# A change to a kernel

A Trainium2 kernel in Tile. Each change is traced through the code before it is run; then its result is given, and at the end why.

## The inputs

From the reference program:

~~~python
D_MODEL = 1024
BATCH = 1
SEQ = 512
DEPTH = 2
D_MIX = D_MODEL
GLA_HEADS = 4
GLA_DK = 64
GLA_DV = 128
GLA_WIDTH = GLA_HEADS * GLA_DV
GLA_KEY_WIDTH = GLA_HEADS * GLA_DK
GLA_GATE_RANK = 16
GLA_GATE_TEMP = 16.0
GLA_CHUNK = 64
MLA_HEADS = 4
MLA_NOPE = 128
MLA_ROPE = 64
MLA_QK = MLA_NOPE + MLA_ROPE
MLA_DV = 128
MLA_WIDTH = MLA_HEADS * MLA_DV
MLA_Q_RANK = 256
MLA_KV_RANK = 128
ROPE_THETA = 10000.0
Q_BLOCK = 128
EPS = 1e-6
IN_SPLITS = (GLA_KEY_WIDTH, GLA_KEY_WIDTH, GLA_WIDTH, GLA_GATE_RANK, GLA_WIDTH,
             MLA_Q_RANK, MLA_KV_RANK, MLA_ROPE, MLA_WIDTH)
D_IN = sum(IN_SPLITS)
DEPTH_2 = 1
HEAD_DIM = 64
DIL_GROUPS = ((128, 1), (512, 4), (2048, 16))
N_GROUPS = 3
HEADS_PER_GROUP = 4
N_ATTN_HEADS = N_GROUPS * HEADS_PER_GROUP
ATTN_W = N_ATTN_HEADS * HEAD_DIM
ATTN_OUT_W = HEADS_PER_GROUP * HEAD_DIM
BLK = 128
SGU_CHUNK = 128
SGU_GROUPS = 4
SGU_W = 512
SGU_GROUP_W = SGU_W // SGU_GROUPS
N_BRANCH = 2
MEM_LEN = 256
MEM_HEADS = 4
def setup_inputs(seed=0):
    out = dict(first_inputs(seed))
    for name, value in second_inputs(seed + 1).items():
        if name != "x":
            out[name + "_2"] = value
    return out
def setup_inputs(seed=0):
    import zlib
    import numpy as np
    out = dict(_drawn_inputs(seed))
    spreads = {}
    factors = {'b_gla_gate': 8.0,
     'gla_norm_g': 4.099,
     'mla_q_norm_g': 8.0,
     'mla_kv_norm_g': 8.0,
     'q_head_g': 8.0,
     'k_head_g': 8.0,
     'g_mix_2': 6.139,
     'b_gate_2': 3.853,
     'g_sgu_2': 8.0,
     'g_cross_2': 8.0,
     'g_mem_2': 8.0,
     'g_ffn_2': 11.857}
    for name, (base, spread) in spreads.items():
        noise = np.random.default_rng([zlib.crc32(name.encode()), seed]).standard_normal(out[name].shape)
        drawn = base * np.exp(spread * noise) if base else spread * noise
        out[name] = __import__('jax').numpy.asarray(drawn.astype(out[name].dtype))
    for name, factor in factors.items():
        out[name] = (out[name] * factor).astype(out[name].dtype)
    return out
~~~

## The kernel

This version passes the check below. Parts that the changes do not touch are left out, as marked.

~~~python
import math
from contextlib import ExitStack
import numpy as np
import concourse.bass as bass
import concourse.tile as tile
from concourse import mybir
from concourse._compat import with_exitstack
F32 = mybir.dt.float32
F32R = mybir.dt.float32r
I32 = mybir.dt.int32
AF = mybir.ActivationFunctionType
ALU = mybir.AluOpType
AX = mybir.AxisListType.X
PSUM = bass.MemoryType.PSUM
P = 128
T = 512
NT = T // P
D = 1024
KD = D // P
DEPTH = 2
EPS = 1e-6
NEG = -1.0e30
GLA_H, GLA_DK, GLA_DV, CH = 4, 64, 128, 64
MLA_H, NOPE, ROPE, MLA_DV = 4, 128, 64, 128
QK = NOPE + ROPE
Q_RANK, KV_RANK, LR = 256, 128, 16
A_W = Q_RANK + KV_RANK + ROPE + LR
GROUPS = ((128, 1), (512, 4), (2048, 16))
ATTN_W = 768
SGU_W = 512
MEM = 256
D_FF = 2816
FH = 11
UNIT = 2048
GC = {}
# ... lines 36 to 40 left out
N_GC = _c
ROW_W = Q_RANK + KV_RANK + 2 * QK
TWO_PI = 2.0 * math.pi
def _pi_parts():
    parts, rest = [], TWO_PI
    for bits in (5, 8, 8):
        e = math.floor(math.log2(rest))
        q = 2.0 ** (e - bits + 1)
        v = math.floor(rest / q) * q
        parts.append(v)
        rest -= v
    parts.append(float(np.float32(rest)))
    return parts
class Weights:
    def __init__(self, k, wts, sizes):
        self.k, self.wts, self.sizes = k, wts, sizes
        self.off = [0]
        for s in sizes:
            self.off.append(self.off[-1] + P * s)
        self.done = {}
        self.n = 0
        self.used = 0
    def ahead(self, upto):
        k, nc = self.k, self.k.nc
        while self.n <= min(upto, len(self.sizes) - 1):
            i, s = self.n, self.sizes[self.n]
            src = self.wts[self.off[i]:self.off[i + 1]].rearrange("(p c) -> p c", p=P)
            hi = k.whi.tile([P, UNIT], F32R, tag="whi", name=f"whi{i}")
            lo = k.wlo.tile([P, UNIT], F32R, tag="wlo", name=f"wlo{i}")
            h = (s // 2 + 7) // 8 * 8
            for a, b in ((0, h), (h, s)):
                raw = k.wraw.tile([P, UNIT // 2], F32, tag="wraw", name=f"wraw{i}_{a}")
# ... lines 73 to 80 left out
    def get(self, n, cols, ahead=1):
        self.ahead(self.used + n - 1 + ahead)
        out = []
        for i in range(self.used, self.used + n):
            hi, lo = self.done.pop(i)
            s = self.sizes[i]
            out.append(tuple(t[:, :s].rearrange("p (k c) -> p k c", c=cols) for t in (hi, lo)))
        self.used += n
        return out
class Fill:
    def __init__(self):
        self.g, self.due, self.n = [], [], 0
    def add(self, gen):
        self.g.append(gen)
    def later(self, d, fn):
        self.due.append((self.n + d, fn))
    def __call__(self, n=1):
# ... lines 98 to 109 left out
    def flush(self):
        while self.g or self.due:
            self()
class Layer:
    def __init__(self):
        self.fill = Fill()
        self.rqs, self.gexp, self.state = [], {}, None
        self.o, self.th, self.parts, self.ready, self.lat = {}, {}, {}, set(), {}
        self.scored = False
        self.oz = []
class K:
    def __init__(self, ctx, tc, I, out, sizes):
        self.ctx, self.tc, self.nc, self.I, self.out = ctx, tc, tc.nc, I, out
        pool = lambda n, b, **kw: ctx.enter_context(tc.tile_pool(name=n, bufs=b, **kw))
# ... lines 124 to 131 left out
        self.smp = pool("sm", 32)
        self.ps = {"z": pool("psz", 2, space=PSUM), "tr": pool("pst", 2, space=PSUM),
                   "s": pool("pss", 3, space=PSUM), "o": pool("pso", 1, space=PSUM)}
        self.W = Weights(self, I["wts"], sizes)
        self.uid = 0
    def name(self, p):
        self.uid += 1
        return f"{p}{self.uid}"
    def psum(self, kind, shape=(P, T)):
        return self.ps[kind].tile(list(shape), F32, tag=kind, name=self.name("ps" + kind))
    def ubig(self, shape=(P, 4, T), dt=F32):
        return self.up.tile(list(shape), dt, tag="u", name=self.name("u"))
    def big(self, shape=(P, 4, T), dt=F32):
        return self.bigp.tile(list(shape), dt, tag="big", name=self.name("big"))
    def t2(self, shape=(P, T), dt=F32):
        return self.t2p.tile(list(shape), dt, tag="t2", name=self.name("t2_"))
    def t1(self, shape=(P, 256), dt=F32):
        return self.t1p.tile(list(shape), dt, tag="t1", name=self.name("t1_"))
    def sm(self, n):
        return self.smp.tile([P, n], F32, tag="sm", name=self.name("sm"))
    def const(self, name, shape, src, dt=F32, eng=None):
        t = self.cst.tile(list(shape), dt, name=name)
        (eng or self.nc.gpsimd).dma_start(t[:], src)
        return t
    def mm3(self, out, lhsT, rhs, start, stop):
        mm = self.nc.tensor.matmul
        mm(out, lhsT[0], rhs[0], start=start, stop=False)
        mm(out, lhsT[0], rhs[1], start=False, stop=False)
        mm(out, lhsT[1], rhs[0], start=False, stop=stop)
    def split(self, hi, lo, src):
        self.nc.scalar.copy(hi, src)
        self.nc.vector.tensor_tensor(lo, src, hi.bitcast(F32), ALU.subtract)
    def transpose(self, out, in_, n=P):
        self.nc.tensor.transpose(out, in_, self.ident[0:n, 0:n])
    def rsqrt(self, out, a):
        n = a.shape[1]
        self.nc.gpsimd.tensor_tensor(out, a, self.mhalf[:, 0:n], ALU.pow)
    def rows(self, l):
        self.row = self.lay.tile([P, ROW_W], F32, name=f"rows{l}", tag="rows")
        self.nc.gpsimd.dma_start(self.row[:], self.I["rows"][l:l + 1, :].partition_broadcast(P))
        self.wgu = self.lay.tile([LR + 1, 256], F32, name=f"wgu{l}", tag="wgu")
        self.nc.gpsimd.dma_start(self.wgu[:], self.I["wgu"][l])
    def constants(self):
        nc, I, cst = self.nc, self.I, self.cst
        self.mhalf = cst.tile([P, 8], F32, name="mhalf")
        nc.vector.memset(self.mhalf[:], -0.5)
        nc.scalar.activation(self.sm(8)[:], self.mhalf[:], AF.Exp)
        x = [self.big(), self.big()]
        self.x = [x[k // 4][:, k % 4, :] for k in range(KD)]
        for k in range(KD):
            (nc.gpsimd if k else nc.sync).dma_start(self.x[k], self.xsrc[k * P:(k + 1) * P, :])
            if k == 5:
                self.rows(0)
            if k == 0:
                self.gcol = self.const("gcol", [P, N_GC], I["gcol"], eng=nc.sync)
        c = self.const("c128", [P, 5 * P + 2 + 32], I["c128"])
        self.ident = c[:, 0:P]
        self.u_cum = c[:, P:2 * P]
        self.u_suf = c[:, 2 * P:3 * P]
        self.cmask = c[:, 3 * P:4 * P]
        self.ones = c[:, 4 * P:5 * P]
        self.chi = c[:, 5 * P:5 * P + 2]
        self.ifr = c[:, 5 * P + 2:5 * P + 34]
        self.amask = self.const("amask", [P, P], I["amask"], I32)
        self.posi = self.const("posi", [P, NT], I["pos"], I32)
        self.bg05 = cst.tile([P, 16], F32, name="bg05")
        nc.vector.tensor_scalar(self.bg05[:], self.gcol[:, GC["bgate"]:GC["bgate"] + 16], 0.5,
                                None, ALU.mult)
    def rope_tables(self):
        nc, cst = self.nc, self.cst
        posf = self.sm(NT)
        nc.vector.tensor_copy(posf[:], self.posi[:])
        self.cos = self.lay.tile([P, NT, ROPE], F32, name="cos")
        self.sin = self.lay.tile([P, NT, ROPE], F32, name="sin")
        ang = self.t2([P, NT, 32])
        for t in range(NT):
            nc.vector.tensor_scalar(ang[:, t, :], self.ifr, posf[:, t:t + 1], None, ALU.mult)
        magic = 1.5 * 2.0 ** 23
        for dst, turn, shift in ((self.sin, 0.0, 0.0), (self.cos, 0.25, 0.5 * math.pi)):
            kk = self.t2([P, NT, 32])
            r = self.t2([P, NT, 32])
            nc.vector.tensor_scalar(kk[:], ang[:], 1.0 / TWO_PI, turn, ALU.mult, ALU.add)
            nc.vector.tensor_scalar(kk[:], kk[:], magic, None, ALU.add)
            nc.vector.tensor_scalar(kk[:], kk[:], -magic, None, ALU.add)
            src = ang
            for part in _pi_parts():
                nc.vector.scalar_tensor_tensor(r[:], kk[:], -part, src[:], ALU.mult, ALU.add)
                src = r
            lim = 3.1415925
            nc.vector.tensor_scalar(r[:], r[:], shift, lim, ALU.add, ALU.min)
            nc.vector.tensor_scalar(r[:], r[:], -lim, None, ALU.max)
            nc.scalar.activation(dst[:, :, 32:ROPE], r[:], AF.Sin)
            nc.vector.tensor_scalar(dst[:, :, 0:32], dst[:, :, 32:ROPE],
                                    1.0 if dst is self.cos else -1.0, None, ALU.mult)
    def load_x(self, src, tiles, eng):
        out = [tiles[k // 4][:, k % 4, :] for k in range(KD)]
        for k in range(KD):
            eng.dma_start(out[k], src[k * P:(k + 1) * P, :])
        return out
    def new_u(self):
        self.uh = [self.ubig(dt=F32R), self.ubig(dt=F32R)]
        self.ul = [self.ubig(dt=F32R), self.ubig(dt=F32R)]
        self.sq = self.t2()
    def u_chunk(self, k, x, gain):
        nc = self.nc
        if k == 0:
            self.new_u()
        g = self.gcol[:, GC[gain] + k:GC[gain] + k + 1]
        hi, lo = self.uh[k // 4][:, k % 4, :], self.ul[k // 4][:, k % 4, :]
        nc.scalar.activation(hi, x, AF.Identity, scale=g)
# ... lines 242 to 248 left out
    def u(self, k, cols):
        return (self.uh[k // 4][:, k % 4, cols], self.ul[k // 4][:, k % 4, cols])
    def r_cols(self, sq=None, nt=NT):
        nc = self.nc
        sq = self.sq if sq is None else sq
        ps = self.psum("tr")
        for t in range(nt):
            nc.tensor.matmul(ps[:, t:t + 1], sq[:, t * P:(t + 1) * P], self.ones[:, 0:1],
                             start=True, stop=True)
        a, r = self.sm(nt), self.sm(nt)
        nc.vector.tensor_scalar(a[:], ps[:, 0:nt], 1.0 / D, EPS, ALU.mult, ALU.add)
        self.rsqrt(r[:], a[:])
        return a, r
    def r_bcast(self, r, dst, nt=NT):
        nc = self.nc
        ps = self.psum("s")
        for t in range(nt):
            nc.tensor.matmul(ps[:, t * P:(t + 1) * P], r[:, t:t + 1].to_broadcast([P, P]),
                             self.ident, start=True, stop=True)
        nc.scalar.copy(dst, ps[:, 0:nt * P])
    def tok_proj(self, t_cols, units, n):
        z = self.psum("z")
        k = 0
        for hi, lo in units:
            for j in range(hi.shape[1]):
                self.mm3(z[:, 0:n], self.u(k, t_cols), (hi[:, j, :], lo[:, j, :]),
                         k == 0, k == KD - 1)
                k += 1
        return z
    def first_proj(self, n, gain):
        x = self.x
        zs = [self.psum(kind) for kind in "ssso"]
# ... lines 281 to 291 left out
        return zs
    def feat_proj(self, unit, cols, rhs, n=T, kind="z"):
        z = self.psum(kind)
        hi, lo = unit
        nk = len(rhs)
        for j in range(nk):
            self.mm3(z[:, 0:n], (hi[:, j, cols], lo[:, j, cols]), rhs[j], j == 0, j == nk - 1)
        return z
    def to_feat(self, src, dsth, dstl, t, gain=None):
        n = dsth.shape[1]
        ps = self.psum("tr", (P, 4, P))
        for c in range(n):
            self.transpose(ps[:, c, :], src[:, c * P:(c + 1) * P])
        ts = slice(t * P, (t + 1) * P)
        hi, lo = dsth[:, :, ts], dstl[:, :, ts]
        if gain is None:
            self.split(hi, lo, ps[:, 0:n, :])
        else:
            self.nc.scalar.activation(hi, ps[:, 0:n, :], AF.Identity, scale=gain)
            self.nc.vector.scalar_tensor_tensor(lo, ps[:, 0:n, :], gain, hi.bitcast(F32),
                                                ALU.mult, ALU.subtract)
    def post_a(self, L, t, z):
# ... lines 314 to 327 left out
        L.lat[t] = lr, z, rc
    def post_b(self, L, t):
        nc = self.nc
        lr, z, rc = L.lat[t]
        cn = self.t2()
        nc.vector.scalar_tensor_tensor(cn[:, 0:256], z[:, 0:256], rc[:, 0:1], L.g_q,
                                       ALU.mult, ALU.mult)
        nc.vector.scalar_tensor_tensor(cn[:, 256:384], z[:, 256:384], rc[:, 1:2], L.g_kv,
                                       ALU.mult, ALU.mult)
        L.lat[t] = lr, cn
    def post_c(self, L, t):
        nc = self.nc
        lr, cn = L.lat.pop(t)
        pst = self.psum("tr")
        self.transpose(pst[0:LR, 0:P], lr[:])
        nc.vector.tensor_copy(L.lrT[0:LR, t * P:(t + 1) * P], pst[0:LR, 0:P])
        self.to_feat(cn, L.ch, L.cl, t)
    def decays(self, L):
        nc = self.nc
        ex = self.big([P, NT, 256])
        for t in range(NT):
            ps = self.psum("s")
            nc.tensor.matmul(ps[:, 0:256], L.lrT[:, t * P:(t + 1) * P], L.wgu[:],
                             start=True, stop=True)
            nc.vector.tensor_scalar(L.la[:, t, :], ps[:, 0:256], 0.0, None, ALU.min)
            nc.vector.scalar_tensor_tensor(ex[:, t, :], L.la[:, t, :], 2.0, ps[:, 0:256],
                                           ALU.mult, ALU.subtract)
            nc.scalar.activation(ex[:, t, :], ex[:, t, :], AF.Exp)
        nc.scalar.activation(ex[:], ex[:], AF.Ln, bias=1.0)
        nc.vector.tensor_tensor(L.la[:], L.la[:], ex[:], ALU.subtract)
    def chunk_decays(self, L):
        nc = self.nc
        ps = self.psum("s", (P, 2, 2 * NT))
        for t in range(NT):
            for c in range(2):
                nc.tensor.matmul(ps[:, c, 2 * t:2 * t + 2], L.la[:, t, c * P:(c + 1) * P],
                                 self.chi, start=True, stop=True)
        L.dec = self.lay.tile([P, 2, 2 * NT], F32, tag="dec", name=self.name("dec"))
        nc.scalar.activation(L.dec[:], ps[:], AF.Exp)
    def queries(self, L, wq, t):
        nc = self.nc
        ts = slice(t * P, (t + 1) * P)
        qn, qp = self.t2((P, 4, P)), self.t1((P, 4, ROPE))
        sq_ = self.sm(4)
        junk = self.t1((P, QK))
        for b in range(2):
            z = self.psum("s")
            for k in range(2):
                bs = slice(b * 384, b * 384 + 384)
                self.mm3(z[:, 0:384], (L.ch[:, k, ts], L.cl[:, k, ts]),
                         (wq[0][:, k, bs], wq[1][:, k, bs]), k == 0, k == 1)
            zv = z[:, 0:384].rearrange("p (h d) -> p h d", h=2)
            hs = slice(2 * b, 2 * b + 2)
            nc.vector.tensor_tensor(qp[:, hs, :], zv[:, :, NOPE:QK],
                                    L.gqk[:, None, NOPE:QK].to_broadcast([P, 2, ROPE]), ALU.mult)
            nc.vector.tensor_tensor(qn[:, hs, :], zv[:, :, 0:NOPE],
                                    L.gqk[:, None, 0:NOPE].to_broadcast([P, 2, NOPE]), ALU.mult)
            for i in range(2):
                nc.scalar.activation(junk[:], zv[:, i, :], AF.Square,
                                     accum_out=sq_[:, 2 * b + i:2 * b + i + 1])
        nc.vector.tensor_scalar(sq_[:], sq_[:], QK * EPS, None, ALU.add)
        rs = self.lay.tile([P, 4], F32, tag="rqs", name=self.name("rqs"), bufs=4)
        self.rsqrt(rs[:], sq_[:])
        L.rqs.append(rs)
        qr = self.t1((P, 4, ROPE))
        self.rope(nc.gpsimd, qr, qp, slice(t, t + 1), 4)
        def nope():
            pq = self.psum("tr", (P, 4, P))
            for h in range(4):
                self.transpose(pq[:, h, :], qn[:, h, :])
            nc.scalar.copy(L.qT[:, :, ts], pq[:])
        def roped():
            pr = self.psum("tr", (P, 4, P))
            for b in range(2):
                self.transpose(pr[:, b, :], qr[:, 2 * b:2 * b + 2, :].rearrange("p h d -> p (h d)"))
            nc.scalar.copy(L.rT[:, 0:2, ts], pr[:, 0:2, :])
        L.fill.later(1, nope)
        L.fill.later(2, roped)
    def keys(self, L, wkv, t):
        nc = self.nc
# ... lines 408 to 411 left out
        for b in range(2):
            z = self.psum("s")
            self.mm3(z[:], (L.ch[:, 2, ts], L.cl[:, 2, ts]),
                     (wkv[0][:, b, :], wkv[1][:, b, :]), True, True)
            zv = z.rearrange("p (h d) -> p h d", h=2)
            sq = self.t1((P, 2, P))
# ... lines 418 to 427 left out
        def scaled():
            for b in range(2):
                nc.vector.tensor_tensor(kn[:, 2 * b:2 * b + 2, :], zk[b][:, :, 0:NOPE],
                                        rk[:, 2 * b:2 * b + 2, None].to_broadcast([P, 2, NOPE]),
                                        ALU.mult)
        def turn():
            pk = self.psum("tr", (P, 4, P))
            for h in range(4):
                self.transpose(pk[:, h, :], kn[:, h, :])
            nc.vector.tensor_copy(L.kT[:, :, ts], pk[:])
            pr = self.psum("tr", (P, 4, P))
            for b in range(2):
                self.transpose(pr[:, b, :], kr[:, 2 * b:2 * b + 2, :].rearrange("p h d -> p (h d)"))
            nc.scalar.copy(L.rT[:, 2:4, ts], pr[:, 0:2, :])
        L.fill.later(1, scaled)
        L.fill.later(2, turn)
    def gla_decay(self, L, t):
        nc = self.nc
        psb = self.psum("s")
        nc.tensor.matmul(psb[:, 0:256], self.u_cum, L.la[:, t, :], start=True, stop=True)
        nc.tensor.matmul(psb[:, 256:512], self.u_suf, L.la[:, t, :], start=True, stop=True)
        e = self.lay.tile([P, 3, 256], F32, tag="gexp", name=self.name("gexp"))
        nc.scalar.activation(e[:, 0, :], psb[:, 0:256], AF.Exp)
        nc.scalar.activation(e[:, 1, :], psb[:, 0:256], AF.Exp, scale=-1.0)
        nc.scalar.activation(e[:, 2, :], psb[:, 256:512], AF.Exp)
        L.gexp[t] = e
    def gla_qk(self, L, t, z):
        nc = self.nc
        e, r = L.gexp.pop(t), L.r
        q_ = self.t2()
        ke = self.lay.tile([P, 256], F32, tag="ke", name=self.name("ke"), bufs=2)
        nc.vector.scalar_tensor_tensor(q_[:, 0:256], z[:, 0:256], L.r8[:, t:t + 1], e[:, 0, :],
                                       ALU.mult, ALU.mult)
        nc.vector.scalar_tensor_tensor(q_[:, 256:512], z[:, 256:512], r[:, t:t + 1], e[:, 1, :],
                                       ALU.mult, ALU.mult)
        nc.vector.scalar_tensor_tensor(ke[:], z[:, 256:512], r[:, t:t + 1], e[:, 2, :],
                                       ALU.mult, ALU.mult)
        L.fill.later(1, lambda: self.gla_turn(L, t, q_, ke))
    def gla_turn(self, L, t, q_, ke):
        nc = self.nc
        pst = self.psum("tr", (P, 4, P))
        for c in range(4):
            self.transpose(pst[:, c, :], q_[:, c * P:(c + 1) * P])
        qkT = self.lay.tile([P, 4, P], F32, tag="qkT", name=self.name("qkT"), bufs=2)
        nc.scalar.copy(qkT[:], pst[:])
        st = [L.state, None]
        last = t == NT - 1
        pus = [self.psum("tr", (P, 2, P)) for _ in range(1 if last else 2)]
        for i in range(2):
            for c, pu in enumerate(pus):
                cs = slice(CH * c, CH * c + CH)
                for par in range(2):
                    h = 2 * i + par
                    nc.tensor.matmul(pu[64 * par:64 * par + 64, i, :],
                                     ke[cs, h * 64:(h + 1) * 64], L.v[cs, t, h * P:(h + 1) * P],
                                     start=True, stop=True)
        for c, pu in enumerate(pus):
            n = 2 * t + c
            new = self.lay.tile([P, 2, P], F32, tag="state", name=self.name("st"), bufs=3)
            if L.state is None:
                nc.vector.tensor_copy(new[:], pu[:])
            else:
                for pr in range(2):
                    nc.vector.scalar_tensor_tensor(new[:, pr, :], L.state[:, pr, :],
                                                   L.dec[:, pr, n:n + 1], pu[:, pr, :],
                                                   ALU.mult, ALU.add)
            L.state = new
            if c == 0:
                st[1] = new
        L.fill.later(1, lambda: self.gla_scores(L, t, qkT, st))
    def gla_scores(self, L, t, qkT, st):
        nc = self.nc
        pas = [self.psum("s", (P, 4, P)) for _ in range(2)]
        for i in range(2):
            for par in range(2):
                b = slice(64 * par, 64 * par + 64)
                nc.tensor.matmul(pas[par][:, i, :], qkT[b, 2 + i, :], qkT[b, i, :],
                                 start=True, stop=True)
        for par in range(2):
            nc.vector.copy_predicated(self.AT[:, par::2, :],
                                      self.amask[:, None, :].to_broadcast([P, 2, P]),
                                      pas[par][:, 0:2, :])
        L.fill.later(1, lambda: self.gla_out(L, t, qkT, st))
    def gla_out(self, L, t, qkT, st):
        nc = self.nc
        po = [self.psum("s", (P, 4, P)), self.psum("s", (P, 4, P))]
        css = [slice(CH * c, CH * c + CH) for c in range(2)]
        for i in range(2):
            for par in range(2):
# ... lines 517 to 526 left out
        og = self.lay.tile([P, 4, P], F32, tag="o", name=self.name("og"), bufs=4)
# ... lines 528 to 533 left out
        def normed():
            for par in range(2):
                nc.vector.tensor_tensor(og[:, par::2, :], po[par][:, 0:2, :],
                                        r4[:, 2 * par:2 * par + 2, None].to_broadcast([P, 2, P]),
                                        ALU.mult)
            L.o["g", t] = og
            self.gated(L, "g", t)
# ... lines 541 to 566 left out
    def mla_turn(self, L, t, h, p):
        nc = self.nc
        pt = self.psum("tr", (P, 4, P))
        for j in range(t + 1):
            self.transpose(pt[:, j, :], p[:, j * P:(j + 1) * P])
        pT = self.t2((P, 4, P))
        if h % 2:
            nc.vector.tensor_copy(pT[:, 0:t + 1, :], pt[:, 0:t + 1, :])
        else:
            nc.scalar.copy(pT[:, 0:t + 1, :], pt[:, 0:t + 1, :])
        return pT
    def mla_values(self, L, t, h, pT, den):
# ... lines 579 to 581 left out
        for j in range(t + 1):
            nc.tensor.matmul(L.po[:, h, :], pT[:, j, :], L.vm[:, j, h * P:(h + 1) * P],
                             start=j == 0, stop=j == t)
        if h == MLA_H - 1:
            rd = self.sm(4)
            nc.vector.reciprocal(rd[:], den[:])
            om = self.lay.tile([P, 4, P], F32, tag="o", name=self.name("om"), bufs=4)
# ... lines 589 to 592 left out
    def attention(self, L):
        its = [(t, hp) for t in range(NT) for hp in range(2)]
        p, pT = {}, {}
        for i in range(len(its) + 2):
# ... lines 597 to 607 left out
            if i == len(its) - 1:
                L.scored = True
                L.parts["m"] = self.big(dt=F32R), self.big(dt=F32R)
                for t in range(NT):
                    self.to_out(L, "m", t)
            L.fill()
    def gate(self, L, kind, t, z):
        nc = self.nc
        th = self.t2()
        nc.scalar.activation(th[:], z[:], AF.Tanh, scale=L.rh[:, t:t + 1])
        nc.vector.scalar_tensor_tensor(th[:], th[:], 1.0, z[:], ALU.add, ALU.mult)
        L.th[kind, t] = th
        self.gated(L, kind, t)
    def gated(self, L, kind, t):
        if (kind, t) not in L.th or (kind, t) not in L.o:
            return
        o = L.o[kind, t].rearrange("p h v -> p (h v)")
        self.nc.vector.scalar_tensor_tensor(o, o, L.rh[:, t:t + 1], L.th.pop((kind, t))[:],
                                            ALU.mult, ALU.mult)
        L.ready.add((kind, t))
        self.to_out(L, kind, t)
    def to_out(self, L, kind, t):
        if (kind, t) not in L.ready or (kind == "m" and not L.scored):
            return
        if kind not in L.parts:
            L.parts[kind] = self.big(dt=F32R), self.big(dt=F32R)
        oh, ol = L.parts[kind]
        L.ready.discard((kind, t))
        o = L.o.pop((kind, t)).rearrange("p h v -> p (h v)")
        L.fill.later(1, lambda: self.to_feat(o, oh, ol, t, L.gain[kind]))
    def tok_fill(self, n, evac, before=None):
        units = self.W.get(2, n)
        for t in range(NT):
            if before is not None:
                before(t)
            z = self.psum("z")
            for half, (hi, lo) in enumerate(units):
                for j in range(4):
                    k = 4 * half + j
                    self.mm3(z[:, 0:n], self.u(k, slice(t * P, (t + 1) * P)),
                             (hi[:, j, :], lo[:, j, :]), k == 0, k == KD - 1)
                if half:
                    evac(t, z)
                yield
    def out_fill(self, L):
        (unit,) = self.W.get(1, T)
        oh, ol = L.parts["g"]
        for m in range(4):
            z = self.psum("zzss"[m])
            cols = slice(m * P, (m + 1) * P)
            for j in range(4):
                self.mm3(z[:], (unit[0][:, j, cols], unit[1][:, j, cols]),
                         (oh[:, j, :], ol[:, j, :]), j == 0, False)
            L.oz.append(z)
            yield
    def layer(self, l):
        nc, W = self.nc, self.W
        L = Layer()
# ... lines 666 to 668 left out
        row, L.wgu = self.row, self.wgu
        L.g_q, L.g_kv = row[:, 0:256], row[:, 256:384]
        gq, gk = row[:, 384:576], row[:, 576:768]
        L.gain = {"g": self.gcol[:, GC["gla"] + l:GC["gla"] + l + 1], "m": None}
        L.ch, L.cl = self.big([P, 3, T], F32R), self.big([P, 3, T], F32R)
        L.kpe = self.lay.tile([P, NT, ROPE], F32, tag="kpe", name=self.name("kpe"))
        L.kpr = self.lay.tile([P, NT, ROPE], F32, tag="kpr", name=self.name("kpr"))
        L.la = self.lay.tile([P, NT, 256], F32, tag="la", name=self.name("la"))
        L.lrT = self.t2([LR + 1, T])
        nc.vector.memset(L.lrT[:], 1.0)
        L.skp = self.sm(NT)
        fill = L.fill
        def roots():
            a, L.r = self.r_cols()
            L.ea = self.sm(NT)
            nc.vector.tensor_scalar(L.ea[:], a[:], EPS, None, ALU.mult)
        vfill = self.tok_fill(T, lambda t, z: nc.scalar.mul(L.v[:, t, :], z[:], L.r[:, t:t + 1]))
        if l == 0:
            zs = self.first_proj(A_W, "n0")
            roots()
            for t in range(NT):
                self.post_a(L, t, zs[t])
            self.rope_tables()
            L.v = self.big()
            fill.add(vfill)
            fill(2)
            for t in range(NT):
                self.post_b(L, t)
                if t:
                    fill()
                    self.post_c(L, t - 1)
            fill()
            self.post_c(L, NT - 1)
        else:
            units = W.get(2, A_W)
            chunks = [(hi[:, j, :], lo[:, j, :]) for hi, lo in units for j in range(4)]
            zs = [self.psum(kind) for kind in "ssso"]
            def latent(t, ks):
                for k in ks:
                    self.mm3(zs[t][:, 0:A_W], self.u(k, tsl[t]), chunks[k], k == 0, k == KD - 1)
# ... lines 709 to 730 left out
        L.r8, L.rh = self.sm(NT), self.sm(NT)
        nc.vector.tensor_scalar(L.r8[:], L.r[:], GLA_DK ** -0.5, None, ALU.mult)
        nc.vector.tensor_scalar(L.rh[:], L.r[:], 0.5, None, ALU.mult)
        L.gqk = self.lay.tile([P, QK], F32, name=f"gqk{l}", tag="gqk")
        nc.vector.tensor_tensor(L.gqk[:, 0:NOPE], gq[:, 0:NOPE], gk[:, 0:NOPE], ALU.mult)
        nc.vector.tensor_copy(L.gqk[:, NOPE:QK], gq[:, NOPE:QK])
        L.qT, L.rT = self.big(), self.big()
# ... lines 738 to 741 left out
        nc.gpsimd.tensor_tensor(kg[:], L.kpe[:], gk[:, None, NOPE:QK].to_broadcast([P, NT, ROPE]),
                                ALU.mult)
        self.rope(nc.gpsimd, L.kpr, kg, slice(0, NT), NT)
        fill()
        for t in range(1, NT):
            self.queries(L, wq, t)
            fill()
        L.kT, L.vm = self.big(), self.big()
        (wkv,) = W.get(1, T, ahead=0)
        self.chunk_decays(L)
        fill.add(self.tok_fill(T, lambda t, z: self.gla_qk(L, t, z),
                               lambda t: self.gla_decay(L, t)))
        fill.add(self.tok_fill(T, lambda t, z: self.gate(L, "g", t, z)))
        fill.add(self.tok_fill(T, lambda t, z: self.gate(L, "m", t, z)))
        for t in range(NT):
            self.keys(L, wkv, t)
            fill(4 if t == NT - 1 else 1)
        self.attention(L)
        self.output(L, ("n1", "mix")[l], l)
    def output(self, L, gain, l):
        nc, W, fill = self.nc, self.W, L.fill
        xn = self.dram.tile([D, T], F32, name=f"x{l}")
        xs = {}
        def load(k):
            if k < KD:
                xs[k] = self.t2()
                nc.sync.dma_start(xs[k][:], self.xsrc[k * P:(k + 1) * P, :])
        def done(k, z):
            self.add_x(xs[k][:], z)
            self.u_chunk(k, xs[k][:], gain)
            nc.sync.dma_start(xn[k * P:(k + 1) * P, :], xs[k][:])
            load(k + 2)
# ... lines 774 to 776 left out
        load(1)
        (oh, ol), (ph, pl) = L.parts["g"], L.parts["m"]
        (unit,) = W.get(1, T)
        for m in range(4):
# ... lines 781 to 786 left out
        units = W.get(2, T)
        rhs = [(x[:, j, :], y[:, j, :]) for x, y in ((oh, ol), (ph, pl)) for j in range(4)]
        for m in range(4):
            cols = slice(m * P, (m + 1) * P)
# ... lines 791 to 797 left out
    def add_x(self, x, z):
        self.nc.vector.tensor_tensor(x, z[:], x, ALU.add)
    def rope(self, eng, dst, src, ts, n):
        a = self.t1((P, n, ROPE))
        h = ROPE // 2
        cc, sn = (x[:, ts, :].to_broadcast([P, n, ROPE]) for x in (self.cos, self.sin))
        eng.tensor_tensor(a[:], src[:], cc, ALU.mult)
        eng.tensor_tensor(dst[:, :, 0:h], src[:, :, h:ROPE], sn[:, :, 0:h], ALU.mult)
        eng.tensor_tensor(dst[:, :, h:ROPE], src[:, :, 0:h], sn[:, :, h:ROPE], ALU.mult)
        eng.tensor_tensor(dst[:], dst[:], a[:], ALU.add)
    def memory(self):
        nc = self.nc
        mh, ml = self.big([P, KD, MEM], F32R), self.big([P, KD, MEM], F32R)
        sq = self.mxp.tile([P, MEM], F32, name="sqmem")
# ... lines 812 to 824 left out
    def feat_fill(self, cols, rhs, evac):
        (unit,) = self.W.get(1, cols)
        for c in range(cols // P):
            z = self.psum("z")
            cs = slice(c * P, (c + 1) * P)
            for k in range(KD):
                self.mm3(z[:], (unit[0][:, k, cs], unit[1][:, k, cs]), rhs[k],
                         k == 0, k == KD - 1)
                if k == KD // 2 - 1:
                    yield
            evac(c, z)
            yield
# ... lines 837 to 850 left out
    def mixer(self, scope):
        nc, W, tc = self.nc, self.W, self.tc
        self.mxp = scope.enter_context(tc.tile_pool(name="mxp", bufs=1))
        self.bigp = scope.enter_context(tc.tile_pool(name="bigm", bufs=6))
        att_scope = ExitStack()
        self.att = att_scope.enter_context(tc.tile_pool(name="att", bufs=1))
# ... lines 857 to 862 left out
        gsg = self.mxp.tile([P, T], F32, name="gsg")
        nc.gpsimd.dma_start(gsg[:], self.I["gsgu"].partition_broadcast(P))
        wsT = self.mxp.tile([P, 4, P], F32, name="wsT")
# ... lines 866 to 872 left out
        mx = self.att.tile([P, 12, 4], F32, tag="mx", name="mx", bufs=1)
        va = []
        for g in range(3):
# ... lines 876 to 878 left out
            for j in range(4):
# ... lines 880 to 884 left out
                elif R is None:
                    R = self.mxp.tile([P, T], F32, name="Rmix")
# ... lines 887 to 899 left out
            vt = self.att.tile([P, NT, 4, 64], F32, tag=f"va{g}", name=f"va{g}", bufs=1)
# ... lines 901 to 907 left out
            for t in range(NT):
# ... lines 909 to 918 left out
                for par in range(2):
                    if g == 0:
                        S = S1[t // 2][:, t % 2, par::2, 256 - n:256]
                        bias = tb1[:, par::2, 256 - n:256]
                    else:
                        S = S23[g - 1][:, t, par::2, :]
# ... lines 925 to 928 left out
        fill = Fill()
# ... lines 930 to 935 left out
        den = self.att.tile([P, 12, 4], F32, tag="den", name="den", bufs=1)
        sel = self.att.tile([4, 4, 64], F32, tag="sel", name="sel", bufs=1)
# ... lines 938 to 949 left out
        def probs(g, t, h):
            return S1[t // 2][:, t % 2, h, :] if g == 0 else S23[g - 1][:, t, h, :]
        def exps(i):
            if i < len(parts):
                hp, g, bl = parts[i]
                for t, off, _, _ in bl:
                    if off == (0 if g or t else P):
                        for h in (2 * hp, 2 * hp + 1):
                            S = probs(g, t, h)[:, off:]
                            nc.scalar.activation(S, S, AF.Exp, bias=nM[:, 4 * min(g, 1) + t, h:h + 1],
                                                 accum_out=den[:, 4 * g + t, h:h + 1])
        def turn(i):
            hp, g, bl = parts[i]
            out = []
            for h in (2 * hp, 2 * hp + 1):
                pt = self.psum("tr", (P, 4, P))
                for j, (t, off, _, _) in enumerate(bl):
                    self.transpose(pt[:, j, :], probs(g, t, h)[:, off:off + P])
                pT = self.t2((P, 4, P))
                nc.vector.tensor_copy(pT[:, 0:len(bl), :], pt[:, 0:len(bl), :])
                out.append(pT)
            return out
# ... lines 972 to 999 left out
        br = br_scope.enter_context(tc.tile_pool(name="br", bufs=1))
        ysh = br.tile([P, 4, T], F32R, name="ysh")
        ysl = br.tile([P, 4, T], F32R, name="ysl")
        th = {}
        def gates(m):
            def evac(i, z):
                th[m, i] = self.t2()
                nc.vector.tensor_tensor(th[m, i][:], z[:], R[:], ALU.mult)
            return evac
# ... lines 1009 to 1015 left out
        def normed(t):
            junk, ss, rv = self.t2(), self.sm(1), self.sm(1)
            v = ysb[:, t, :]
            nc.scalar.activation(junk[:], v, AF.Square, accum_out=ss[:])
            nc.vector.tensor_scalar(ss[:], ss[:], 1.0 / SGU_W, EPS, ALU.mult, ALU.add)
            self.rsqrt(rv[:], ss[:])
            fill.later(1, lambda: nc.vector.scalar_tensor_tensor(v, v, rv[:], gsg[:],
                                                                 ALU.mult, ALU.mult))
            fill.later(2, lambda: mixed(t))
        def mixed(t):
            pm = self.psum("s", (P, 4, P))
            for g in range(4):
                nc.tensor.matmul(pm[:, g, :], wsT[:, g, :], ysb[:, t, g * P:(g + 1) * P],
                                 start=True, stop=True)
            for g in range(4):
                gs = slice(g * P, (g + 1) * P)
                nc.vector.scalar_tensor_tensor(ysb[:, t, gs], pm[:, g, :],
                                               self.gcol[:, bs + g:bs + g + 1],
                                               zu[:, t, gs], ALU.add, ALU.mult)
            fill.later(1, lambda: self.to_feat(ysb[:, t, :], ysh, ysl, t))
# ... lines 1036 to 1076 left out
    def maxima(self, mx, fill):
        nc = self.nc
        tsl = [slice(t * P, (t + 1) * P) for t in range(NT)]
        M = self.t2()
# ... lines 1081 to 1091 left out
        ps = self.psum("s")
# ... lines 1093 to 1097 left out
        self.nM = self.att.tile([P, 8, 4], F32, tag="nM", name="nM", bufs=1)
        nc.vector.tensor_scalar(self.nM[:], psv[:, 0:8, :], -1.0, None, ALU.mult)
    def spread(self, den, sel, oT, yh, yl, fill):
        nc = self.nc
        nc.vector.tensor_tensor(den[:, 4:8, :], den[:, 4:8, :], den[:, 8:12, :], ALU.add)
        M = self.t2()
# ... lines 1104 to 1120 left out
    def cross(self):
# ... lines 1122 to 1126 left out
        R = self.t1()
# ... lines 1128 to 1132 left out
        fill = Fill()
        def mem_k(hp):
            (unit,) = W.get(1, 256)
            for b in range(2):
                z = self.feat_proj(unit, slice(b * P, (b + 1) * P), rhs, MEM)
                nc.vector.tensor_tensor(mkT[:, 2 * hp + b, :], z[:, 0:MEM], R[:], ALU.mult)
                yield
# ... lines 1140 to 1152 left out
        PT = [self.big([P, 2, 2, T]), self.big([P, 2, 2, T])]
# ... lines 1154 to 1169 left out
        def turn(hp, t, p):
            pt = self.psum("tr", (P, 2, 2, P))
            for b in range(2):
                for m in range(2):
                    self.transpose(pt[:, b, m, :], p[:, b, m * P:(m + 1) * P])
            if t % 2:
                nc.vector.tensor_copy(PT[hp][:, :, :, tsl[t]], pt[:])
            else:
                nc.scalar.copy(PT[hp][:, :, :, tsl[t]], pt[:])
# ... lines 1179 to 1205 left out
    def ffn(self, scope):
        nc, W = self.nc, self.W
        self.bigp = scope.enter_context(self.tc.tile_pool(name="bigf", bufs=6))
        fp = scope.enter_context(self.tc.tile_pool(name="ffn", bufs=1))
        tsl = [slice(t * P, (t + 1) * P) for t in range(NT)]
        rhs = [self.u(k, slice(0, T)) for k in range(KD)]
        R = None
        for half in range(2):
            ah = [self.big(dt=F32R) for _ in range(3)]
            al = [self.big(dt=F32R) for _ in range(3)]
            for f in range(FH):
# ... lines 1217 to 1221 left out
                if first:
                    _, r = self.r_cols()
                    zu = self.feat_proj(unit, slice(P, 2 * P), rhs)
                    R, Rh = fp.tile([P, T], F32, name="Rf"), fp.tile([P, T], F32, name="Rh")
# ... lines 1226 to 1245 left out
        ss = fp.tile([P, 2, NT], F32, name="ssf")
        def finish(n, t, z):
            nc.vector.tensor_tensor(y[n][:, t, :], z[:], y[n][:, t, :], ALU.add)
            junk = self.t2()
            nc.scalar.activation(junk[:], y[n][:, t, :], AF.Square, accum_out=ss[:, n, t:t + 1])
# ... lines 1251 to 1284 left out
    def run(self):
        tc, nc = self.tc, self.nc
        self.xsrc = self.I["xT"]
        with ExitStack() as scope:
            self.lay = scope.enter_context(tc.tile_pool(name="lay", bufs=1))
            self.bigp = scope.enter_context(tc.tile_pool(name="bigl", bufs=7))
            self.constants()
            self.AT = self.lay.tile([P, 4, P], F32, name="AT")
# ... lines 1293 to 1295 left out
        res = self.ctx.enter_context(tc.tile_pool(name="res", bufs=1))
        x = [res.tile([P, 4, T], F32, name=f"x{i}") for i in range(2)]
# ... lines 1298 to 1302 left out
def tile_body(ctx: ExitStack, tc: tile.TileContext, I, out, sizes):
    K(ctx, tc, I, out, sizes).run()
def _kpack(w, rows, cols):
    w = w[rows][:, cols]
    k = w.shape[0] // P
    return w.reshape(k, P, -1).transpose(1, 0, 2).reshape(P, -1)
def _units(I):
    U = []
    r_ = lambda a, b: slice(a * P, b * P)
    for l in range(DEPTH):
        w = I["w_in"][l]
        a_cols = np.r_[1552:2000, 1024:1040]
        two = lambda c: [_kpack(w, r_(0, 4), c), _kpack(w, r_(4, 8), c)]
        U += two(a_cols)
        U += two(slice(512, 1024))
# ... lines 1318 to 1335 left out
    for mp in range(KD // 2):
        for m in (2 * mp, 2 * mp + 1):
            cols = np.r_[gl + m * P:gl + m * P + P, gl + D + m * P:gl + D + m * P + P]
            U.append(_kpack(w, slice(None), cols))
        c = slice(mp * 256, mp * 256 + 256)
        U.append(np.concatenate([_kpack(wa, slice(None), c), _kpack(ws, slice(None), c)], 1))
    for mp in range(4):
        U.append(_kpack(I["w_out_2"][0], slice(None), slice(mp * 256, mp * 256 + 256)))
# ... lines 1344 to 1351 left out
    for half in range(2):
        for f in range(half * FH, half * FH + FH):
            cols = np.r_[f * P:f * P + P, D_FF + f * P:D_FF + f * P + P]
            U.append(_kpack(gu, slice(None), cols))
        if half == 0:
# ... lines 1357 to 1362 left out
def _slopes():
    n = 12
    pow2 = lambda m: [(2.0 ** (-8.0 / m)) ** (i + 1) for i in range(m)]
    c = 2 ** int(math.floor(math.log2(n)))
    s = pow2(c) + pow2(2 * c)[0::2][:n - c]
    return np.array(sorted(s, reverse=True), dtype=np.float32).reshape(3, 4)
def _shape_constants():
    i = np.arange(P)
    same = (i[:, None] // CH) == (i[None, :] // CH)
    cum = np.where(same & (i[:, None] <= i[None, :]), 1.0 / 16.0, 0.0)
    suf = np.where(same & (i[:, None] > i[None, :]), 1.0 / 16.0, 0.0)
    cmask = np.where(i[None, :] <= i[:, None], 0.0, NEG)
    chi = np.where((i[:, None] // CH) == np.arange(2)[None, :], 1.0 / 16.0, 0.0)
    ifr = np.float32(10000.0) ** (-np.arange(0, ROPE, 2, dtype=np.float32) / np.float32(ROPE))
    c128 = np.concatenate([np.eye(P), cum, suf, cmask, np.ones((P, P)), chi,
                           np.broadcast_to(ifr, (P, 32))], 1).astype(np.float32)
    amask = (same & (i[:, None] <= i[None, :])).astype(np.int32)
    sl = _slopes()
    steps = (i[:, None] + P) - np.arange(2 * P)[None, :]
    ok = (steps >= 0) & (steps <= P)
    b1 = np.stack([np.where(ok, -sl[0, h] * (steps * 1).astype(np.float32), NEG) for h in range(4)], 1)
    d = i[:, None] - i[None, :]
    b2 = np.stack([np.where(d >= 0, -sl[1, h] * (d * 4).astype(np.float32), NEG) for h in range(4)], 1)
    ok3 = (d >= 0) & (d % 4 == 0)
    b3 = np.stack([np.where(ok3, -sl[2, h] * (d * 4).astype(np.float32), NEG) for h in range(4)], 1)
    tb = np.concatenate([b.reshape(P, -1) for b in (b1, b2, b3)], 1).astype(np.float32)
    return c128, amask, tb
def _layout(I):
    col = lambda v: np.asarray(v).reshape(-1, P).T
    c128, amask, tb = _shape_constants()
    units = _units(I)
    A = {
        "wts": np.concatenate([np.ascontiguousarray(u).reshape(-1) for u in units]),
        "xT": I["x"][0].T,
        "memT": I["mem_2"][0].T,
        "pos": I["positions"].reshape(NT, P).T,
        "gcol": np.concatenate([col(I["norm_g"][0]), col(I["norm_g"][1]), col(I["g_mix_2"]),
                                col(I["g_cross_2"]), col(I["g_mem_2"]), col(I["g_ffn_2"]),
                                col(I["b_gate_2"]), I["b_sgu_spatial_2"][0].T, I["gla_norm_g"].T], 1),
        "rows": np.concatenate([I["mla_q_norm_g"], I["mla_kv_norm_g"], I["q_head_g"],
                                I["k_head_g"]], 1),
        "wgu": np.concatenate([I["w_gla_gate_up"], I["b_gla_gate"][:, None, :]], 1),
        "gsgu": I["g_sgu_2"],
        "gfin": I["g_final_2"][None],
        "wsT": I["w_sgu_spatial_2"][0].transpose(2, 0, 1),
        "c128": c128, "amask": amask, "tb": tb,
    }
    return {k: np.ascontiguousarray(v) for k, v in A.items()}, [u.shape[1] for u in units]
def build(A, sizes):
    import concourse.bacc as bacc
    nc = bacc.Bacc("TRN2", target_bir_lowering=False, num_devices=1)
    I = {k: nc.dram_tensor(k, v.shape, mybir.dt.from_np(v.dtype), kind="ExternalInput").ap()
         for k, v in A.items()}
    out = nc.dram_tensor("out_0_dram", (T, D), F32, kind="ExternalOutput").ap()
    with tile.TileContext(nc) as tc:
        tile_body(tc, I, out, sizes)
    return nc
def kernel(**inputs):
    from concourse.bass_utils import run_bass_kernel_spmd
    A, sizes = _layout({k: np.asarray(v) for k, v in inputs.items()})
    nc = build(A, sizes)
    r = run_bass_kernel_spmd(nc, [A], core_ids=[0])
    return np.asarray(r.results[0]["out_0_dram"])[None]
~~~

## The check

Each version is built for the chip and then run in the instruction-level simulator with its race detector on. The run must end, and the outputs must be finite and agree with the reference within bounds. A version can fail by a data race, a semaphore race, a deadlock, NaN or inf, wrong values, a read of memory that it has not written, or a refusal by the build. The simulator fills memory that was never written with NaN and refuses most reads of bytes that still belong to an earlier tile. Tile gives a tile its slot at its first write; tiles of one tag take their slots in the order in which the code first writes them, while other ready work may be reordered; a deadlock over slots is found when the kernel is built.

## Change 1, to the kernel above

~~~diff
--- before.py
+++ after.py
@@ -184,14 +184,13 @@
                 self.rows(0)
             if k == 0:
                 self.gcol = self.const("gcol", [P, N_GC], I["gcol"], eng=nc.sync)
-        c = self.const("c128", [P, 5 * P + 2 + 32], I["c128"])
+        c = self.const("c128", [P, 5 * P + 32], I["c128"])
         self.ident = c[:, 0:P]
         self.u_cum = c[:, P:2 * P]
         self.u_suf = c[:, 2 * P:3 * P]
         self.cmask = c[:, 3 * P:4 * P]
         self.ones = c[:, 4 * P:5 * P]
-        self.chi = c[:, 5 * P:5 * P + 2]
-        self.ifr = c[:, 5 * P + 2:5 * P + 34]
+        self.ifr = c[:, 5 * P:5 * P + 32]
         self.amask = self.const("amask", [P, P], I["amask"], I32)
         self.posi = self.const("posi", [P, NT], I["pos"], I32)
         self.bg05 = cst.tile([P, 16], F32, name="bg05")
@@ -355,15 +354,6 @@
             nc.scalar.activation(ex[:, t, :], ex[:, t, :], AF.Exp)
         nc.scalar.activation(ex[:], ex[:], AF.Ln, bias=1.0)
         nc.vector.tensor_tensor(L.la[:], L.la[:], ex[:], ALU.subtract)
-    def chunk_decays(self, L):
-        nc = self.nc
-        ps = self.psum("s", (P, 2, 2 * NT))
-        for t in range(NT):
-            for c in range(2):
-                nc.tensor.matmul(ps[:, c, 2 * t:2 * t + 2], L.la[:, t, c * P:(c + 1) * P],
-                                 self.chi, start=True, stop=True)
-        L.dec = self.lay.tile([P, 2, 2 * NT], F32, tag="dec", name=self.name("dec"))
-        nc.scalar.activation(L.dec[:], ps[:], AF.Exp)
     def queries(self, L, wq, t):
         nc = self.nc
         ts = slice(t * P, (t + 1) * P)
@@ -454,6 +444,10 @@
     def gla_qk(self, L, t, z):
         nc = self.nc
         e, r = L.gexp.pop(t), L.r
+        pd = self.psum("tr", (P, 2, P))
+        for pr in range(2):
+            self.transpose(pd[:, pr, :], e[:, 0, pr * P:(pr + 1) * P])
+        nc.vector.tensor_copy(L.dec[:, :, 2 * t:2 * t + 2], pd[:, :, CH - 1::CH])
         q_ = self.t2()
         ke = self.lay.tile([P, 256], F32, tag="ke", name=self.name("ke"), bufs=2)
         nc.vector.scalar_tensor_tensor(q_[:, 0:256], z[:, 0:256], L.r8[:, t:t + 1], e[:, 0, :],
@@ -634,7 +628,7 @@
         oh, ol = L.parts[kind]
         L.ready.discard((kind, t))
         o = L.o.pop((kind, t)).rearrange("p h v -> p (h v)")
-        L.fill.later(1, lambda: self.to_feat(o, oh, ol, t, L.gain[kind]))
+        L.fill.later(2, lambda: self.to_feat(o, oh, ol, t, L.gain[kind]))
     def tok_fill(self, n, evac, before=None):
         units = self.W.get(2, n)
         for t in range(NT):
@@ -691,7 +685,7 @@
             self.rope_tables()
             L.v = self.big()
             fill.add(vfill)
-            fill(2)
+            fill()
             for t in range(NT):
                 self.post_b(L, t)
                 if t:
@@ -748,7 +742,7 @@
             fill()
         L.kT, L.vm = self.big(), self.big()
         (wkv,) = W.get(1, T, ahead=0)
-        self.chunk_decays(L)
+        L.dec = self.lay.tile([P, 2, 2 * NT], F32, tag="dec", name=self.name("dec"))
         fill.add(self.tok_fill(T, lambda t, z: self.gla_qk(L, t, z),
                                lambda t: self.gla_decay(L, t)))
         fill.add(self.tok_fill(T, lambda t, z: self.gate(L, "g", t, z)))
@@ -1372,9 +1366,8 @@
     cum = np.where(same & (i[:, None] <= i[None, :]), 1.0 / 16.0, 0.0)
     suf = np.where(same & (i[:, None] > i[None, :]), 1.0 / 16.0, 0.0)
     cmask = np.where(i[None, :] <= i[:, None], 0.0, NEG)
-    chi = np.where((i[:, None] // CH) == np.arange(2)[None, :], 1.0 / 16.0, 0.0)
     ifr = np.float32(10000.0) ** (-np.arange(0, ROPE, 2, dtype=np.float32) / np.float32(ROPE))
-    c128 = np.concatenate([np.eye(P), cum, suf, cmask, np.ones((P, P)), chi,
+    c128 = np.concatenate([np.eye(P), cum, suf, cmask, np.ones((P, P)),
                            np.broadcast_to(ifr, (P, 32))], 1).astype(np.float32)
     amask = (same & (i[:, None] <= i[None, :])).astype(np.int32)
     sl = _slopes()
~~~

### Trace

1. The diff, hunk by hunk.
 - `constants`: the `c128` tile shrinks from 674 to 672 columns, `self.chi` goes, and `self.ifr` moves to 640:672.
 - `chunk_decays`: removed, with its "s" PSUM tile, its 8 matmuls, its Exp and its "dec" allocation.
 - `gla_qk`: a new PSUM tile `pd` of tag "tr", shape (128, 2, 128), two transposes of `e[:, 0, :]`, and a VectorE copy into `L.dec[:, :, 2t:2t+2]`.
 - `to_out`: `to_feat` is queued with `later(2)` instead of `later(1)`.
 - `layer`: `fill(2)` becomes `fill()` before the `post_b` loop.
 - `layer`: `L.dec` is now only allocated where `chunk_decays` was called.
 - `_shape_constants`: `chi` is dropped from the concatenation.

2. Constants. The host array is eye, cum, suf, cmask and ones (5·128 = 640), then 32 columns of `ifr`: 672. The tile is `5 * P + 32` = 672, and the DMA shapes agree. `ifr` at 640:672 is the last block. The only printed reader of `self.chi` was the removed method, so no printed name is left undefined.

3. Does the new decay equal the old one? The old value was exp of the sum of `la` over one 64-token chunk, divided by 16. In `gla_decay`, `matmul(psb[:, 0:256], self.u_cum, L.la[:, t, :])` gives out[j] = Σᵢ cum[i,j]·la[i], with cum = 1/16 where the chunk is the same and i ≤ j. The sum is inclusive, so rows 63 and 127 hold the full chunk sums. `e[:, 0, :]` is its Exp with scale 1. Transposed, key channels lie on partitions and tokens on columns; `pd[:, :, CH - 1::CH]` picks columns 63 and 127, shape [128, 2, 2]. The destination `2 * t:2 * t + 2` has the same shape. The reader uses `L.dec[:, pr, n:n + 1]` with n = 2t + c, so channel block and chunk line up. The values match up to rounding.

4. Are the operands legal? Each transpose takes a [128, 128] F32 SBUF slice with the F32 identity and writes 512 bytes per partition; two make 1 KiB, inside one 2 KiB bank. The copy has one PSUM input and an SBUF output on VectorE, which the Trainium skill's PSUM page allows; a strided read there costs only speed. The two transposes use disjoint columns and neither accumulates, so a clearing of written-bits by the second harms nothing.

5. Is every column of `L.dec` written before it is read? `gla_qk(t)` writes columns 2t and 2t+1, then queues `gla_turn` with `later(1)`.
 - t = 0: columns 0, 1 are written. With `L.state is None`, c = 0 reads nothing; c = 1 reads column 1.
 - t = 2: columns 4, 5 are written, then read.
 - t = 3: columns 6, 7 are written; `pus` has one entry, so only column 6 is read.

 Every write precedes its read in the code, and Tile adds the wait from VectorE to VectorE. "dec" has one slot; layer 1's first write follows layer 0's last `gla_turn` read.

6. Which waits left with the removed block? It ordered TensorE reads of `la`, ScalarE's Exp and later VectorE reads. The replacement reads `e`, whose Exp writer is in `gla_decay(t)`, called as `before(t)` earlier in the same loop trip. "gexp" has one slot; `gla_decay(t+1)` comes after `gla_qk(t)` in code, so the slot is released by the transposes and the three vector reads. Nothing in the chain from `pd` to `dec` needs the next `gexp`.

7. Can `pd` jam the two "tr" slots? It is written, copied and finished inside `gla_qk`. The printed "tr" users (`nope`, `roped`, `turn`, `gla_turn`, `mla_turn`, `to_feat`, `r_cols`, `post_c`) also emit the evacuation in the same call, so none keeps a slot across a fill step. `gla_turn` takes `pst` and two `pus` in sequence; `pst` frees with its copy to `qkT`. The second `pus` then proceeds. The evacuation of `pd` needs only `dec`, already free. No cycle appears.

8. `fill()` for `fill(2)`. `tok_fill` yields 8 times; step 1 does the first half of t = 0, step 2 evacuates into `L.v`. Does the later first write of `L.v` alter the order of tag "big"? Step 2 now runs at trip t = 1, in the `fill()` just before `post_c(L, 0)`, which first writes `L.ch` and `L.cl`. The order v, ch, cl is kept. `W.get` for the values still happens in the first step, so units are drawn in the same order.

 Do the values still finish? Printed steps in layer 0 are 1 + 3 + 1, then 1 + 3 around `queries`: 9, against 10 before. Eight yields are needed, so all `L.v` evacuations are emitted before the GLA generator starts. `L.r` exists already from `roots()`.

9. `later(2)` for `to_feat`. Could `out_fill` read `oh, ol` before the last token tile is in? Count from the first GLA step: `gla_qk(3)` at 8, its output a few steps later; gate "g" for t = 3 at step 16; `to_feat` moves from 16 to 17. Gate "m" occupies steps 17 to 24. The insertion point of `out_fill` is left out; queued after the gates it begins at about 25, well past 17.

10. For "m", `values` for t = 3 land at i = 9, and the last `to_feat` then falls due after the attention loop. `output` binds `fill`, but the lines using it are left out. `Fill.flush` loops `while self.g or self.due`, so a flush there covers either delay; that call itself is unseen.

11. Does the longer hold of tag "o" (4 slots) close a cycle? `og` tiles 0 to 3 and `om` tiles 0 to 3 share it. The fifth waits for g0's `to_feat`, due one step later. That needs a "tr" slot and the parts tiles, whose "big" slots come from tiles such as `ch` and `cl`, finished after `keys(3)`. It needs no `om`. An indirect path through `po`, `pT` and "t2" would require "t2" to fill within one step; pool sizes are left out, so this stays a small residue. "m" tiles held until `scored` number at most four, which fits.

12. Space: the constants and PSUM shape shrink or reuse existing slots, and `dec` keeps its size. No growth.

13. Weighing: no printed line shows a fault. The riskiest new access is the read of `L.dec[:, pr, n:n + 1]`, closed by the copy in `gla_qk` ahead of `later(1)`. Residual doubt lies in the unseen drain of the delayed `to_feat` calls and the tight "o" slots. The forecast is a pass.

Verdict before the run: it passes the check (chance of passing: 86 in 100).

### Result

The version passed the check.

## Why change 1 passed

A near version read memory that it had not written, or went out of bounds:

~~~text
RuntimeError: Attempt to read data for sbuf tensor dec126_824 (id: 131) accessed memory that's uninitialized
~~~

From that version to this one:

~~~diff
--- before.py
+++ after.py
@@ -185,5 +185,5 @@
             if k == 0:
                 self.gcol = self.const("gcol", [P, N_GC], I["gcol"], eng=nc.sync)
-        c = self.const("c128", [P, 5 * P + 2 + 32], I["c128"])
+        c = self.const("c128", [P, 5 * P + 32], I["c128"])
         self.ident = c[:, 0:P]
         self.u_cum = c[:, P:2 * P]
@@ -191,6 +191,5 @@
         self.cmask = c[:, 3 * P:4 * P]
         self.ones = c[:, 4 * P:5 * P]
-        self.chi = c[:, 5 * P:5 * P + 2]
-        self.ifr = c[:, 5 * P + 2:5 * P + 34]
+        self.ifr = c[:, 5 * P:5 * P + 32]
         self.amask = self.const("amask", [P, P], I["amask"], I32)
         self.posi = self.const("posi", [P, NT], I["pos"], I32)
@@ -446,9 +445,8 @@
         nc = self.nc
         e, r = L.gexp.pop(t), L.r
-        if t < NT - 1:
-            pd = self.psum("tr", (P, 2, P))
-            for pr in range(2):
-                self.transpose(pd[:, pr, :], e[:, 0, pr * P:(pr + 1) * P])
-            nc.vector.tensor_copy(L.dec[:, :, 2 * t:2 * t + 2], pd[:, :, CH - 1::CH])
+        pd = self.psum("tr", (P, 2, P))
+        for pr in range(2):
+            self.transpose(pd[:, pr, :], e[:, 0, pr * P:(pr + 1) * P])
+        nc.vector.tensor_copy(L.dec[:, :, 2 * t:2 * t + 2], pd[:, :, CH - 1::CH])
         q_ = self.t2()
         ke = self.lay.tile([P, 256], F32, tag="ke", name=self.name("ke"), bufs=2)
@@ -1369,7 +1367,6 @@
     suf = np.where(same & (i[:, None] > i[None, :]), 1.0 / 16.0, 0.0)
     cmask = np.where(i[None, :] <= i[:, None], 0.0, NEG)
-    chi = np.where((i[:, None] // CH) == np.arange(2)[None, :], 1.0 / 16.0, 0.0)
     ifr = np.float32(10000.0) ** (-np.arange(0, ROPE, 2, dtype=np.float32) / np.float32(ROPE))
-    c128 = np.concatenate([np.eye(P), cum, suf, cmask, np.ones((P, P)), chi,
+    c128 = np.concatenate([np.eye(P), cum, suf, cmask, np.ones((P, P)),
                            np.broadcast_to(ifr, (P, 32))], 1).astype(np.float32)
     amask = (same & (i[:, None] <= i[None, :])).astype(np.int32)
~~~

The place most easily broken is the carried state. `gla_turn` reads `L.dec[:, pr, n:n + 1]` with n = 2t + c, and those columns are now filled piecemeal, two per `gla_qk(t)`. Previously one Exp in `chunk_decays` wrote all eight columns, and that protected every read.

The line that keeps it right is `nc.vector.tensor_copy(L.dec[:, :, 2 * t:2 * t + 2], pd[:, :, CH - 1::CH])`, run for every t before `gla_turn` is queued with `later(1)`. At t = 3 `pus` still has one entry, so column 6 is read.

The near version put the copy under `if t < NT - 1`, which leaves columns 6 and 7 unwritten. Its message reports an uninitialized read of `dec126_824`. It names the tile and not the column. Columns 0 to 5 are written there too, and of columns 6 and 7 the printed code reads only column 6, in `gla_turn` for the last token tile.

The values agree because `u_cum` sums inclusively within a chunk of 64. Columns 63 and 127 of the transposed `e[:, 0, :]` therefore hold the Exp of the whole chunk's sum over 16, as `chi` gave.

The deciding rule, that each byte is written before it is read, comes from the stated check and the message. Behaviour on a chip was not run.

The trace in hindsight. The forecast was right. Step 5 decided it: it ran t = 0, 2 and 3 and noted that the last tile still reads column 6, one of the columns the near version left unwritten. Step 3 settled the values.



Steps 8 and 9 count fill steps through the left-out `__call__`. Step 10 places `values` and the final flush on left-out lines, and step 11 reasons about "o" and "t2" with the size of the "t2" pool and the attention lines left out. The pass settles those doubts for the simulator: the delayed `to_feat` calls were drained in time and the "o" slots closed no cycle.

To carry over. When one write of a whole table is replaced by slice writes per loop trip, list the slices written and the slices read for every trip, the shortened last one included. A last trip that does less work may still read its first slice.
